# A change to a kernel

A Trainium2 kernel in raw Bass. Each change is traced through the code before it is run; then its result is given, and at the end why.

## The inputs

From the reference program:

~~~python
D_MODEL = 1024
BATCH = 1
SEQ = 512
DEPTH = 2
RET_HEADS = 4
RET_DK = 128
RET_DV = 128
RET_CHUNK = 128
ROPE_BASE = 10000.0
GDN_HEADS = 4
GDN_DK = 128
GDN_DV = 128
GDN_CHUNK = 64
SHORT_CONV = 4
RET_WIDTH = RET_HEADS * RET_DV
GDN_WIDTH = GDN_HEADS * GDN_DV
MIX0_OUT = RET_WIDTH + GDN_WIDTH
MIX0_SPLITS = (RET_HEADS * RET_DK, RET_HEADS * RET_DK, RET_WIDTH, RET_WIDTH,
               GDN_HEADS * GDN_DK, GDN_HEADS * GDN_DK, GDN_WIDTH, GDN_WIDTH,
               GDN_HEADS, GDN_HEADS)
MIX0_IN = sum(MIX0_SPLITS)
D_RNN = D_MODEL
LRU_BLOCKS = 8
LRU_BLOCK = D_RNN // LRU_BLOCKS
LRU_CONV = 4
LRU_C = 8.0
D_FF = ((8 * D_MODEL // 3 + 127) // 128) * 128
FFN_CONV = 3
EPS = 1e-6
N_EVEN = (DEPTH + 1) // 2
N_ODD = DEPTH // 2
HEAD_DIM = 64
SB_HEADS = 8
SWA_HEADS = 8
SWA_KV_HEADS = 2
WINDOW = 128
BLOCK = 128
D_FF_2 = 4 * D_MODEL
ROPE_THETA = 10000.0
NORM_EPS = 1e-6
N_BRANCHES = 2
SB_WIDTH = SB_HEADS * HEAD_DIM
SWA_Q_WIDTH = SWA_HEADS * HEAD_DIM
def setup_inputs(seed=0):
    out = dict(first_inputs(seed))
    for name, value in second_inputs(seed + 1).items():
        if name != "x":
            out[name + "_2"] = value
    return out
def setup_inputs(seed=0):
    import zlib
    import numpy as np
    out = dict(_drawn_inputs(seed))
    spreads = {}
    factors = {'gdn_out_gain': 4.845,
     'lru_b_a': 8.0,
     'lru_b_x': 8.0,
     'ffn_conv_b': 4.536,
     'mix_norm_g_2': 4.674,
     'q_norm_g_2': 8.0,
     'k_norm_g_2': 8.0,
     'sinks_2': 8.0}
    for name, (base, spread) in spreads.items():
        noise = np.random.default_rng([zlib.crc32(name.encode()), seed]).standard_normal(out[name].shape)
        drawn = base * np.exp(spread * noise) if base else spread * noise
        out[name] = __import__('jax').numpy.asarray(drawn.astype(out[name].dtype))
    for name, factor in factors.items():
        out[name] = (out[name] * factor).astype(out[name].dtype)
    return out
~~~

## The kernel

This version passes the check below. Parts that the changes do not touch are left out, as marked.

~~~python
import numpy as np
import concourse.bass as bass
import concourse.mybir as mybir
F32 = mybir.dt.float32
F32R = mybir.dt.float32r
BF16 = mybir.dt.bfloat16
ALU = mybir.AluOpType
ACT = mybir.ActivationFunctionType
AX = mybir.AxisListType
P = 128
T = 512
D = 1024
KT = D // P
TC = T // P
HEADS = 4
DK = 128
# ... lines 17 to 22 left out
LEVELS = 7
# ... lines 24 to 36 left out
    cols, at = {}, 0
# ... lines 38 to 83 left out
ORDER = unit_order()
UNIT = {name: n for n, name in enumerate(ORDER)}
N_UNITS = len(ORDER)
def unit_bank(name):
    kind, *at = name
# ... lines 89 to 95 stand in the diff
EARLY_Y, LATE_Y = (0, 1, 4, 5, 2, 6), (3, 7)
MIX_OUT_BLOCKS = [(m, kk) for m in range(KT) for kk in EARLY_Y] + [(m, kk) for m in range(KT) for kk in LATE_Y]
LATE_BANK = (0, 1, 5, 6, 2, 3, 4, 7)
BANK = {name: unit_bank(name) for name in ORDER}
for _layer in range(LAYERS2):
    for _n, _name in enumerate([_u for _pair in range(4) for _u in between_pairs(_layer, _pair)]):
        BANK[_name] = _n % 2
class Done:
    def __init__(self, sem, plan):
        self.sem, self.plan, self.n = sem, plan, 0
    def mark(self, *event):
        self.n += 1
        self.plan[event] = self.n
        return self.sem, 1
    def at(self, *event):
        return self.sem, self.plan.get(event, 1)
    def now(self):
        return self.sem, self.n
# ... lines 114 to 116 left out
    def mark(self):
        return self.sem, 1
    def at(self, u):
        return self.sem, u + 1
class Arena:
    def __init__(self, nc, name, base):
        self.nc, self.name, self.at = nc, name, base
    def take(self, name, shape, dt=F32):
        size = int(np.prod(shape[1:])) * (2 if dt == BF16 else 4)
        t = self.nc.alloc_sbuf_tensor_at(f"{name}_{self.name}", shape, dt, offset=self.at)
        self.at += -(-size // 32) * 32
        return t
class Kernel:
    def __init__(self, nc, plans, wstream, w_vec, w_con, xT, out):
        self.nc = nc
        self.wstream, self.w_vec, self.w_con, self.xT, self.out = wstream, w_vec, w_con, xT, out
# ... lines 133 to 138 stand in the diff
        self.raw_full = [nc.alloc_semaphore(f"raw_full{s}") for s in range(RAW)]
        self.x_loaded = [nc.alloc_semaphore(f"x_loaded{n}") for n in range(X_PARTS)]
        self.vec_loaded = nc.alloc_semaphore("vec_loaded")
        self.small_loaded = nc.alloc_semaphore("small_loaded")
        self.mix_loaded = nc.alloc_semaphore("mix_loaded")
        self.decay_loaded = nc.alloc_semaphore("decay_loaded")
        self.att_loaded = nc.alloc_semaphore("att_loaded")
        self.out_stored = nc.alloc_semaphore("out_stored")
# ... lines 147 to 156 left out
        self.y_hi = sbuf("y_hi", [P, KT, T], F32R)
# ... lines 158 to 162 left out
        self.sq2 = sbuf("sq", [P, 2, T])
        self.sq = self.sq2[:, 0, :]
        self.eps_col = sbuf("eps_col", [P, 1])
        self.rstd = sbuf("rstd", [P, T])
        self.scale = sbuf("scale", [P, T])
        self.base = arena.at
        self.lru_g = Arena(nc, "k", gates_at).take("lru_g", [P, KT, T])
        self.bank = [nc.alloc_psum_tensor(f"bank{b}", [P, T], F32) for b in range(8)]
        self.ident, self.ones, self.halves = (self.con[:, CON[n][0]:CON[n][0] + P] for n in ("ident", "ones", "halves"))
    def vcol(self, name, i=0, n=1):
        at = VEC[name] + i
        return self.vec[:, at:at + n]
    def const(self, name):
        at, w = CON[name]
        return self.w_con[:, at:at + w]
def mixer_memory(k):
    take = Arena(k.nc, "mix", k.base).take
    k.cos128, k.sin128, k.decay = take("cos", [P, T]), take("sin", [P, T]), take("decay", [P, T])
    k.tri_le, k.levels = take("tri_le", [P, P]), take("levels", [P, LEVELS, P])
    k.col = {n: take(n, [P, HEADS, TC]) for n in ("beta", "g", "gc", "egl", "tail", "kscale")}
    k.t8 = [take(f"t8{i}", [P, TC, HEADS]) for i in range(3)]
    k.neg_a = take("neg_a", [P, HEADS])
# ... lines 185 to 193 stand in the diff
    k.state, k.vnew = take("state", [P, P]), take("vnew", [P, P])
    k.mix_lands = [k.mpad[1][:, 3:], k.mpad[0][:, 3:], k.mpad[2][:, 3:], k.gate_d[:]]
    k.mix_lands += [k.land_r[n][:] for n in (2, 0, 1, 3)]
def ffn_memory(k, arena):
    return ([arena.take(f"fpad{j}", [P, T + 2]) for j in range(2)], [arena.take(f"cv{j}", [P, T]) for j in range(2)])
def lru_memory(k):
    take = Arena(k.nc, "lru", k.base).take
# ... lines 201 to 207 left out
    take = arena.take
# ... lines 209 to 216 left out
    arena.at = shared
# ... lines 218 to 223 left out
    k.rot = Arena(k.nc, "att", k.ssum_at).take("rot", [P, T])
# ... lines 225 to 227 left out
    arena.at = shared
    k.g_t = take("g_t", [P, 2, 2, T])
    k.m_hi, k.m_lo = take("m_hi", [P, KT, T], F32R), take("m_lo", [P, KT, T], F32R)
    arena.at = shared
# ... lines 232 to 237 left out
class Fill:
    def __init__(self, units, piece):
        self.units, self.piece, self.at = list(units), piece, 0
    def part(self, n=1):
        for _ in range(n):
            if self.at < PARTS * len(self.units):
                n_unit, at = divmod(self.at, PARTS)
                self.piece(n_unit, self.units[n_unit], at)
# ... lines 246 to 253 stand in the diff
    for _, j in order:
        next(tasks[j][0], None)
    for steps, *_ in tasks:
        assert next(steps, None) is None
# ... lines 258 to 261 left out
def filling(fill, parts):
    for _ in range(parts - 1):
        fill.part()
# ... lines 265 to 270 left out
    b, at = [(2, 0), (3, 0), (4, 0), (3, T - P)][j]
# ... lines 272 to 276 left out
def ch(x, c):
    return x[:, c * P:c * P + P]
def by_tile(x):
    return x[:].rearrange("p (c i) -> p c i", c=TC)
def pe_program(k):
    pe, bank = k.nc.tensor, k.bank
    act_done, dve_done, unit_done, lo_done = k.act_done, k.dve_done, k.unit_done, k.lo_done
    mark = k.pe_done.mark
# ... lines 285 to 288 left out
        pe.matmul(dst, wh, rh, start=start, stop=False)
        pe.matmul(dst, wh, rl, start=False, stop=False)
        return pe.matmul(dst, wl, rh, start=False, stop=stop)
    def blocks(u, b, ks, xh, xl, K, made=None):
# ... lines 293 to 297 left out
        for kk in ks:
            if made:
                pe.wait_ge(*dve_done.at(*made(kk)))
# ... lines 301 to 317 left out
    def sum_squares(dst, src, stage):
        pe.wait_ge(*dve_done.at("ssum", stage, KT - 1))
        pe.matmul(dst, k.ones, src[:], start=True, stop=True).then_inc(*mark("norm", stage))
# ... lines 321 to 323 left out
    for kk in range(KT):
        pe.wait_ge(*dve_done.at("x", "mix", kk))
# ... lines 326 to 331 left out
    def fill_piece(n, name, at):
        u = UNIT[name]
        blocks(u, BANK[name], range(2 * at, 2 * at + 2), k.x_hi, k.x_lo, KT)
        if at == PARTS - 1:
            emptied[BANK[name]] = (dve_done, ("fill", u))
    first = Fill([("mix", 0, n) for n in range(2, 8)], fill_piece)
    first.part(4)
    pe.wait_ge(*dve_done.at("ba"))
    for c in range(TC):
        mm = pe.transpose(ch(bank[3], c), ch(k.mrot, c), k.ident)
    mm.then_inc(*mark("ba_t"))
    first.part(8)
    pe.wait_ge(k.mix_loaded, 64)
    pe.wait_ge(*dve_done.at("g"))
    g2 = k.col["g"][:].rearrange("p h c -> p (h c)")
# ... lines 347 to 392 stand in the diff
                             3: dve_done.at("pj", hd, 0)}[j])
                if j == 0:
# ... lines 395 to 400 stand in the diff
                mm = pe.matmul(ch(bank[6], c), ch(k.xs, c), ch(k.invT, c), start=True, stop=True)
# ... lines 402 to 415 stand in the diff
        pe.wait_ge(*dve_done.at("invT", hd, LEVELS - 1))
        for c in range(TC):
            pe.matmul(ch(bank[4], c), ch(k.invT, c), ch(k.expg, c), start=True, stop=True)
            mm = pe.matmul(ch(bank[5], c), ch(k.kb, c), ch(k.invT, c), start=True, stop=True)
        mm.then_inc(*mark("uw", hd))
        pe.wait_ge(*dve_done.at("pj", hd, 3))
        for j in range(TC):
            mm = pe.matmul(bank[2][:, j * P:T], k.vt_r[:, j, :], k.pj[:, KEY_AT[j]:KEY_AT[j] + T - j * P],
                           start=j == 0, stop=j == TC - 1)
        mm.then_inc(*mark("ret", hd))
        for c in range(TC):
# ... lines 427 to 440 stand in the diff
    def mix_out_piece(n, name, at):
        u = UNIT[name]
        m, third = divmod(n * PARTS + at, 3)
        b = m % 2
# ... lines 445 to 449 left out
        for i in range(2):
            kk = EARLY_Y[2 * third + i]
            pe.wait_ge(*dve_done.at("mix_y", kk))
# ... lines 453 to 460 left out
    for hd in range(HEADS):
# ... lines 462 to 469 left out
    for four in range(2):
        u = UNIT["mix_out", 6 + four]
        pe.wait_ge(*lo_done.at(u))
        for i, kk in enumerate(LATE_Y):
            pe.wait_ge(*dve_done.at("mix_y", kk))
# ... lines 475 to 510 left out
    for half, between, after in ((0, ("lru_x", 5), [("lru_x", 6), ("lru_x", 7), ("lru_gate", 0)]),
                                 (1, ("lru_gate", 1), [("lru_gate", m) for m in range(2, LRU_TILES)])):
# ... lines 513 to 524 left out
        at = (layer, pair)
# ... lines 526 to 571 left out
        at = (layer, m)
# ... lines 573 to 664 left out
def act_program(k):
    act, bank, vcol = k.nc.scalar, k.bank, k.vcol
    pe_done, act_done, dve_done, unit_done = k.pe_done, k.act_done, k.dve_done, k.unit_done
    hi_done, mark, now = k.hi_done, act_done.mark, act_done.now
# ... lines 669 to 677 left out
    def ln_exp_tables():
        act.preload_act_table_set("natural_log_exp_and_others")
    def inverse_root(dst, src, scale, *event):
        act.activation(dst, src, ACT.Ln, scale=scale, bias=k.eps_col[:]).then_inc(*mark())
        act.wait_ge(*now())
        act.activation(dst, dst, ACT.Exp, scale=-0.5).then_inc(*mark(*event))
# ... lines 684 to 687 left out
    def next_x(stage, m, gain, both_gains=False):
# ... lines 689 to 691 left out
        act.activation(k.sq2[:, m % 2, :], k.h[:, m, :], ACT.Square).then_inc(*mark("h_sq", stage, m))
        if both_gains:
            if m >= 1:
                act.wait_ge(*dve_done.at("ssum2", stage, m - 1))
            act.activation(k.rstd[:], k.h[:, m, :], ACT.Square,
                           scale=vcol("norm_final", m)).then_inc(*mark("h_sq2", stage, m))
# ... lines 698 to 708 left out
    act.dma_start(k.cos128[:], k.const("cos128")).then_inc(k.mix_loaded, 16)
    act.dma_start(k.sin128[:], k.const("sin128")).then_inc(k.mix_loaded, 16)
    act.dma_start(k.tri_le[:], k.const("tri_le")).then_inc(k.mix_loaded, 16)
    act.dma_start(k.levels[:], k.const("levels")).then_inc(k.mix_loaded, 16)
# ... lines 713 to 731 left out
    ln_exp_tables()
# ... lines 733 to 735 left out
    act.activation(k.t8[1][:], k.t8[1][:], ACT.Exp, scale=-1.0).then_inc(*mark())
    act.wait_ge(*now())
    act.activation(k.t8[1][:], k.t8[1][:], ACT.Ln, bias=1.0).then_inc(*mark())
    act.activation(k.neg_a[:], vcol("a_log", 0, HEADS), ACT.Exp).then_inc(*mark("neg_a"))
    first.part(8)
    act.wait_ge(*dve_done.at("tail"))
    act.activation(k.col["egl"][:], bank[7][:, 0:HEADS * TC].rearrange("p (h c) -> p h c", h=HEADS),
# ... lines 743 to 790 stand in the diff
        for c in range(TC):
            fill.part()
# ... lines 793 to 807 stand in the diff
        mixer_head(hd, Fill(more, fill_piece))
    for m in range(KT):
        if m % 4 == 3:
            act.wait_ge(*unit_done.at(UNIT["mix_out", 6 + m // 4]))
            w_split()
        act.wait_ge(*dve_done.at("mix_added", m))
        next_x(("ffn", 0), m, vcol("norm_ffn", m))
    def conv_ffn(layer, next_stage, next_gain, next_at):
        norm(("ffn", layer))
        pad, cv = k.ffn_mem[layer]
        for first, n in FF_GROUPS:
            for i in range(first, first + n):
                for j in range(2):
# ... lines 821 to 826 left out
                    act.activation(cv[j][:], pad[j][:, 2:], ACT.Identity, scale=vcol("ffn_conv", m * 3 + layer * 132 + 2),
                                   bias=vcol("ffn_conv_b", m + layer * 44)).then_inc(*mark("tap", layer, i, j))
                    if j == 0:
                        act.wait_ge(*dve_done.at("conv", layer, i, 0))
                        act.activation(cv[0][:], cv[0][:], ACT.Silu).then_inc(*mark("silu", layer, i))
                act.wait_ge(*dve_done.at("hid", layer, i))
                act.activation(k.y_hi[:, i - first, :], cv[1][:], ACT.Copy).then_inc(*mark("ffn_y", layer, i))
# ... lines 834 to 837 left out
    act.activation(k.c8[:, 0, :], vcol("lru_lambda", 0, LRU_TILES), ACT.Abs).then_inc(*mark())
    act.wait_ge(*now())
    act.activation(k.c8[:, 0, :], k.c8[:, 0, :], ACT.Exp, scale=-1.0).then_inc(*mark())
    act.wait_ge(*now())
    act.activation(k.c8[:, 0, :], k.c8[:, 0, :], ACT.Ln, bias=1.0).then_inc(*mark("lam_log"))
    def lru_x(m):
# ... lines 844 to 847 left out
        act.activation(k.xr[:, m, :], k.lpad[j][:, 3:], ACT.Identity, scale=vcol("lru_conv", m * 4 + 3),
                       bias=vcol("lru_conv_b", m)).then_inc(*mark("lru_tap", m))
        act.wait_ge(*dve_done.at("lru_conv", m))
        act.activation(k.y_hi[:, m, :], k.xr[:, m, :], ACT.Copy).then_inc(*mark("lru_xr", m))
# ... lines 852 to 870 left out
    def lru_decay(first):
        act.wait_ge(*dve_done.at("c8"))
        for m in range(first, first + 2):
# ... lines 874 to 879 left out
            act.activation(k.th[:, j, :], k.rr[:, m % 4, :], ACT.Tanh,
                           scale=k.c8[:, 0, m:m + 1]).then_inc(*mark("lru_tanh", m))
# ... lines 882 to 924 left out
    for dst, name in ((k.negs[:, 0, :], "neg_tri"), (k.negs[:, 1, :], "neg_ones"), (k.masks[:, 0:P], "sb_mask"),
                      (k.masks[:, P:4 * P], "swa_mask"), (k.cos64[:], "cos64"), (k.sin64[:], "sin64")):
# ... lines 927 to 935 left out
        at = (layer, pair)
# ... lines 937 to 964 left out
        at = (layer, m)
# ... lines 966 to 1047 left out
def dve_program(k):
    dve, bank, vcol = k.nc.vector, k.bank, k.vcol
    pe_done, act_done, dve_done, unit_done = k.pe_done, k.act_done, k.dve_done, k.unit_done
    mark, now = dve_done.mark, dve_done.now
    def w_low():
# ... lines 1053 to 1056 left out
        dve.tensor_tensor(k.w_lo[:, u % SPLIT, :], k.raw[:, u % RAW, :], k.w_hi[:, u % SPLIT, :].bitcast(F32),
                          ALU.subtract).then_inc(*k.lo_done.mark())
        k.next_lo += 1
    def next_x(stage, m, gain, both_gains=False):
        dve.wait_ge(*act_done.at("x_hi", stage, m))
        dve.scalar_tensor_tensor(k.x_lo[:, m, :], k.h[:, m, :], gain, k.x_hi[:, m, :].bitcast(F32), ALU.mult,
                                 ALU.subtract).then_inc(*mark("x", stage, m))
        dve.wait_ge(*act_done.at("h_sq", stage, m))
        if m == 0:
            dve.tensor_copy(k.ssum[:], k.sq2[:, 0, :]).then_inc(*mark("ssum", stage, m))
        else:
            dve.wait_ge(*dve_done.at("ssum", stage, m - 1))
            dve.tensor_tensor(k.ssum[:], k.ssum[:], k.sq2[:, m % 2, :], ALU.add).then_inc(*mark("ssum", stage, m))
        if both_gains:
            dve.wait_ge(*act_done.at("h_sq2", stage, m))
            if m == 0:
                dve.tensor_copy(k.ssum2[:], k.rstd[:]).then_inc(*mark("ssum2", stage, m))
            else:
                dve.tensor_tensor(k.ssum2[:], k.ssum2[:], k.rstd[:], ALU.add).then_inc(*mark("ssum2", stage, m))
    def norm(stage):
        dve.wait_ge(*act_done.at("scale", stage))
    def scaled(dst, src, *event):
        return dve.tensor_tensor(dst, src, k.scale[:], ALU.mult).then_inc(*mark(*event))
    def down(units, stage=None, gain=None, gain_at=0, both_gains=False):
        for m, name in enumerate(units):
            u = UNIT[name]
            dve.wait_ge(*unit_done.at(u))
            dve.tensor_tensor(k.h[:, m, :], k.h[:, m, :], bank[BANK[name]][:], ALU.add).then_inc(*mark("added", u))
            w_low()
            if stage:
                next_x(stage, m, k.both_gains[:, m:m + 1] if both_gains else vcol(gain, gain_at + m), both_gains)
    dve.memset(k.eps_col[:], EPS).then_inc(*mark("eps"))
    dve.wait_ge(k.vec_loaded, 16)
    for m in range(KT):
# ... lines 1091 to 1093 left out
        next_x("mix", m, vcol("norm_mix", m))
    norm("mix")
    for j in range(3):
        dve.memset(k.mpad[j][:, 0:3], 0.0).then_inc(*mark())
    def fill_piece(n, name, at):
# ... lines 1099 to 1104 stand in the diff
            dve.wait_ge(*pe_done.at("vr_t", hd - 1))
        if hd > 0 and n in (5, 6):
            dve.wait_ge(*pe_done.at("score", hd - 1, 3))
        dve.wait_ge(*unit_done.at(u))
        scaled(k.mix_lands[n], bank[BANK[name]][:], "fill", u)
        w_low()
    dve.wait_ge(*unit_done.at(UNIT["ba",]))
    scaled(k.mrot[:], bank[BANK["ba",]][:], "ba")
    w_low()
    begun = Fill([("mix", 0, n) for n in range(2)], fill_piece)
    begun.rest()
    first = Fill([("mix", 0, n) for n in range(2, 8)], fill_piece)
    first.part(4)
    dve.wait_ge(*act_done.at("beta"))
    for c in range(TC):
        dve.tensor_tensor(k.t8[0][:, c, :], ch(bank[3], c)[:, HEADS:2 * HEADS], vcol("dt_bias", 0, HEADS),
                          ALU.add).then_inc(*mark("dt"))
    dve.wait_ge(*act_done.at("neg_a"))
    dve.scalar_tensor_tensor(k.t8[2][:], k.t8[0][:], 0.0, k.t8[1][:], ALU.max, ALU.add).then_inc(*mark())
# ... lines 1124 to 1129 left out
    gc_ps = bank[6][:, 0:HEADS * TC].rearrange("p (h c) -> p h c", h=HEADS)
    dve.wait_ge(*pe_done.at("g_sums"))
    dve.tensor_copy(k.col["gc"][:], gc_ps).then_inc(*mark())
    dve.wait_ge(*now())
    dve.tensor_tensor(k.col["tail"][:], gl_ps, k.col["gc"][:], ALU.subtract).then_inc(*mark("tail"))
    dve.wait_ge(*act_done.at("tail"))
    dve.tensor_tensor(k.col["kscale"][:], k.col["kscale"][:], k.col["beta"][:], ALU.mult).then_inc(*mark())
    first.rest()
    dve.wait_ge(k.mix_loaded, 64)
    def scaled_tiles(dst, src, name, hd, *event):
        for c in range(TC):
            dve.tensor_scalar(ch(dst, c), src if src.shape[-1] == P else ch(src, c), k.col[name][:, hd, c:c + 1], None,
# ... lines 1142 to 1195 stand in the diff
                dve.wait_ge(*pe_done.at("qk", hd))
                dve.tensor_tensor(k.dec[:], bank[5][:], k.dec[:], ALU.mult).then_inc(*mark("attn", hd))
# ... lines 1198 to 1241 stand in the diff
        dve.wait_ge(*act_done.at("o_root", hd))
        dve.scalar_tensor_tensor(us[:], bank[7][:], vcol("gdn_gain"), k.rstd[:], ALU.mult, ALU.mult).then_inc(*mark())
        dve.wait_ge(*now())
        dve.tensor_tensor(us[:], us[:], k.mg[:], ALU.mult).then_inc(*mark("o", hd))
        dve.wait_ge(*act_done.at("mix_y", hd + HEADS))
        dve.tensor_tensor(k.y_lo[:, hd + HEADS, :], us[:], k.y_hi[:, hd + HEADS, :].bitcast(F32),
                          ALU.subtract).then_inc(*mark("mix_y", hd + HEADS))
        fill.rest()
    def mix_out_piece(n, name, at):
        m, third = divmod(n * PARTS + at, 3)
        if third == 2:
            dve.wait_ge(*(unit_done.at(UNIT[name]) if at == PARTS - 1 else pe_done.at("mix_begun", m)))
            dve.tensor_tensor(k.h[:, m, :], k.h[:, m, :], bank[m % 2][:], ALU.add).then_inc(*mark("mix_begun", m))
        if at == PARTS - 1:
            w_low()
    for hd in range(HEADS):
# ... lines 1258 to 1261 left out
    for m in range(KT):
# ... lines 1263 to 1265 left out
        dve.tensor_tensor(k.h[:, m, :], k.h[:, m, :], bank[LATE_BANK[m]][:], ALU.add).then_inc(*mark("mix_added", m))
# ... lines 1267 to 1269 left out
    def conv_ffn(layer, next_stage, next_gain, next_at):
# ... lines 1271 to 1274 left out
        for first, n in FF_GROUPS:
            for i in range(first, first + n):
                for j in range(2):
# ... lines 1278 to 1281 left out
                    w0 = m * 3 + layer * 132
                    dve.wait_ge(*act_done.at("tap", layer, i, j))
                    for s in range(2):
                        dve.wait_ge(*now())
                        dve.scalar_tensor_tensor(cv[j][:], pad[j][:, s:s + T], vcol("ffn_conv", w0 + s), cv[j][:],
                                                 ALU.mult, ALU.add).then_inc(*mark("conv", layer, i, j))
                dve.wait_ge(*act_done.at("silu", layer, i))
# ... lines 1289 to 1392 left out
    for kk in range(KT):
# ... lines 1394 to 1396 left out
        at = (layer, pair)
# ... lines 1398 to 1421 left out
    def rope(dst, rot):
        for a in range(0, P, 64):
            lo, hi = slice(a, a + 32), slice(a + 32, a + 64)
            dve.wait_ge(*now())
            dve.tensor_tensor(rot[lo, :], dst[hi, :], k.sin64[hi, :], ALU.mult).then_inc(*mark())
            dve.wait_ge(*now())
            dve.tensor_tensor(rot[hi, :], dst[lo, :], k.sin64[lo, :], ALU.mult).then_inc(*mark())
        dve.wait_ge(*now())
        dve.tensor_tensor(dst[:], dst[:], k.cos64[:], ALU.mult).then_inc(*mark())
        dve.wait_ge(*now())
        return dve.tensor_tensor(dst[:], dst[:], rot[:], ALU.add)
    def window(layer, m):
        at = (layer, m)
# ... lines 1435 to 1468 left out
    def attention(layer):
        def fill_piece(n, name, at):
# ... lines 1471 to 1473 left out
            if name[0] == "merge":
                dst, factor = k.gates[:, name[2], name[3], :], 1.0
            elif name[0] == "kv":
                dst, factor = (k.wk, k.wo)[name[2]], 1.0
            else:
                dst, factor = k.lands[name[3]], 0.125 if name[3] == 0 else 1.0
# ... lines 1480 to 1493 left out
        rope(k.wk, k.rot).then_inc(*mark())
# ... lines 1495 to 1499 left out
    def merge(layer):
        for m in range(KT):
# ... lines 1502 to 1513 left out
            dve.tensor_tensor(g[:, 0, :], g[:, 0, :], g[:, 1, :], ALU.add).then_inc(*mark("merged", layer, m))
            w_low()
            dve.wait_ge(*act_done.at("merged_hi", layer, m))
            dve.tensor_tensor(k.m_lo[:, m, :], g[:, 0, :], k.m_hi[:, m, :].bitcast(F32),
                              ALU.subtract).then_inc(*mark("merged_lo", layer, m))
    for layer in range(LAYERS2):
# ... lines 1520 to 1523 left out
        for g in range(MLP_GROUPS):
            for i in range(KT):
# ... lines 1526 to 1531 left out
                dve.tensor_tensor(k.y_lo[:, i, :], k.rel[:, j, :], k.y_hi[:, i, :].bitcast(F32),
                                  ALU.subtract).then_inc(*mark("mlp_y", layer, g, i))
# ... lines 1534 to 1538 left out
def sp_program(k):
    sp = k.nc.sync
    for u in range(N_UNITS):
        if u == 3:
            sp.wait_ge(k.x_loaded[X_PARTS - 1], 16)
# ... lines 1544 to 1553 stand in the diff
def build(scratch, nc, *args):
    plans = {}
    copies = [scratch.dram_tensor(f"scratch{n}", a.shape, F32, kind="ExternalInput").ap() for n, a in enumerate(args)]
    emit(scratch, plans, *copies)
    emit(nc, plans, *args)
# ... lines 1559 to 1567 left out
    for hd in range(HEADS):
# ... lines 1569 to 1615 left out
def pack_vectors(a):
# ... lines 1617 to 1619 left out
    def taps(x):
        return x.reshape(x.shape[0], -1, P).transpose(2, 1, 0).reshape(P, -1)
# ... lines 1622 to 1639 left out
def constants():
# ... lines 1641 to 1644 left out
    lev = []
# ... lines 1646 to 1662 left out
    for hd in range(HEADS):
# ... lines 1664 to 1685 left out
~~~

## The check

Each version is built for the chip and then run in the instruction-level simulator with its race detector on. The run must end, and the outputs must be finite and agree with the reference within bounds. A version can fail by a data race, a semaphore race, a deadlock, NaN or inf, wrong values, a read of memory that it has not written, or a refusal by the build. The simulator fills memory that was never written with NaN and refuses most reads of bytes that still belong to an earlier tile.

## Change 1, to the kernel above

~~~diff
--- before.py
+++ after.py
@@ -89,7 +89,7 @@
     if kind == "ba":
         return 2
     if kind == "mix" and at[0] == 0:
-        return (0, 1, 4, 5, 0, 1, 4, 0)[at[1]]
+        return (0, 1, 4)[at[1] % 3]
     if kind in ("mix", "merge", "pair", "kv"):
         return at[-1] % 2
     return (2 * at[1] + at[2] if kind == "up" else at[-1]) % 4
@@ -133,6 +133,7 @@
         self.pe_done = Done(nc.alloc_semaphore("pe_done"), plans.setdefault("pe", {}))
         self.act_done = Done(nc.alloc_semaphore("act_done"), plans.setdefault("act", {}))
         self.dve_done = Done(nc.alloc_semaphore("dve_done"), plans.setdefault("dve", {}))
+        self.pool_done = Done(nc.alloc_semaphore("pool_done"), plans.setdefault("pool", {}))
         self.unit_done = Numbered(nc.alloc_semaphore("unit_done"))
         self.hi_done = Numbered(nc.alloc_semaphore("hi_done"))
         self.lo_done = Numbered(nc.alloc_semaphore("lo_done"))
@@ -185,9 +186,12 @@
     k.mpad = [take(f"pad{j}", [P, T + 3]) for j in range(3)]
     k.gate_d = take("gate_d", [P, T])
     k.land_r = [take(f"land_r{j}", [P, T]) for j in range(4)]
-    k.mq, k.mk, k.mv, k.mg, k.mrot = [take(n, [P, T]) for n in ("q", "k", "v", "g", "rot")]
+    k.mq, k.mk, k.mv = [[take(f"{n}{j}", [P, T]) for j in range(2)] for n in ("q", "k", "v")]
     k.vt_r = take("vt_r", [P, TC, P])
     k.pj = take("pj", [P, KEYS])
+    k.mg, k.mrot, k.k_sq = [take(n, [P, T]) for n in ("g", "rot", "k_sq")]
+    k.q_sq = k.sq2[:, 1, :]
+    k.taps = [take("tap", [P, T])[:], k.pj[:, 0:T], k.pj[:, T:2 * T]]
     k.dec, k.decb, k.expg = [take(n, [P, T]) for n in ("dec", "decb", "expg")]
     k.um, k.xs, k.inv, k.invT = [take(n, [P, T]) for n in ("um", "xs", "inv", "invT")]
     k.kb, k.kt = [take(n, [P, T]) for n in ("kb", "kt")]
@@ -246,8 +250,9 @@
                 self.at += 1
     def rest(self):
         self.part(PARTS * len(self.units) - self.at)
+CONV_ORDER = (1, 0, 2)
 def head_shares(hd):
-    return (3, 3, 2, 2, 1) if hd + 1 < HEADS else (2, 2, 1, 1, 1)
+    return (3, 2, 2, 2, 1) if hd + 1 < HEADS else (2, 1, 1, 1, 1)
 def interleave(*tasks):
     order = sorted((first + (last - first) * (i + 1) / n, j)
                    for j, (_, n, first, last) in enumerate(tasks) for i in range(n))
@@ -347,46 +352,57 @@
     pe.matmul(bank[6][:, 0:HEADS * TC], k.tri_le[:], g2, start=True, stop=True)
     pe.matmul(bank[7][:, 0:HEADS * TC], k.ones, g2, start=True, stop=True).then_inc(*mark("g_sums"))
     first.rest()
+    def norm_sums(hd, which):
+        src, b = (k.k_sq[:], 7) if which == "k" else (k.q_sq, 5)
+        pe.wait_ge(*act_done.at(which + "_sq", hd))
+        pe.matmul(bank[b][:], k.ones, src, start=True, stop=True).then_inc(*mark(which + "_sum", hd))
+    pe.wait_ge(*act_done.at("tail"))
+    norm_sums(0, "k")
+    norm_sums(0, "q")
     def mixer_head(hd, fill):
-        share = head_shares(hd)
+        share, following = head_shares(hd), hd + 1 < HEADS
+        mk, mq, mv = k.mk[hd % 2], k.mq[hd % 2], k.mv[hd % 2]
         v_r, q_r, k_r = k.land_r[2], k.land_r[0], k.land_r[1]
+        pe.wait_ge(*act_done.at("q_root", hd))
         for c in range(TC):
             mm = pe.matmul(ch(bank[5], c), k.col["g"][:, hd, c:c + 1].to_broadcast([P, P]), k.tri_le[:], start=True, stop=True)
         mm.then_inc(*mark("g_cols", hd))
-        fill.part(share[0])
         pe.wait_ge(*act_done.at("beta"))
         for c in range(TC):
             mm = pe.matmul(ch(bank[6], c), k.col["beta"][:, hd, c:c + 1].to_broadcast([P, P]), k.ident, start=True, stop=True)
         mm.then_inc(*mark("beta_cols", hd))
-        pe.wait_ge(*act_done.at("k_sq", hd))
-        pe.matmul(bank[3][:], k.ones, k.mrot[:], start=True, stop=True).then_inc(*mark("k_sum", hd))
-        pe.wait_ge(*act_done.at("q_sq", hd))
-        pe.matmul(bank[7][:], k.ones, k.sq, start=True, stop=True).then_inc(*mark("q_sum", hd))
+        fill.part(share[0])
+        pe.wait_ge(*dve_done.at("k_unit", hd))
+        if hd > 0:
+            pe.wait_ge(*act_done.at("ret_root", hd - 1))
+            pe.wait_ge(*dve_done.at("state", hd - 1, TC))
+        for c in range(TC):
+            pe.matmul(ch(bank[4], c), ch(mk, c), ch(mk, c), start=True, stop=True)
+            mm = pe.transpose(ch(bank[3], c), ch(mk, c), k.ident)
+        mm.then_inc(*mark("kk", hd))
         pe.wait_ge(*dve_done.at("fill", UNIT["mix", hd, 4]))
+        if hd > 0:
+            pe.wait_ge(*act_done.at("o_root", hd - 1))
         for c in range(TC):
             mm = pe.transpose(ch(bank[2], c), ch(v_r, c), k.ident)
         mm.then_inc(*mark("vr_t", hd))
         fill.part(share[1])
-        fill.part(share[2])
-        pe.wait_ge(*dve_done.at("k_unit", hd))
+        pe.wait_ge(*dve_done.at("q_unit", hd))
+        pe.wait_ge(*act_done.at("expg", hd))
         for c in range(TC):
-            pe.matmul(ch(bank[4], c), ch(k.mk, c), ch(k.mk, c), start=True, stop=True)
-            mm = pe.transpose(ch(bank[3], c), ch(k.mk, c), k.ident)
-        mm.then_inc(*mark("kk", hd))
-        pe.wait_ge(*dve_done.at("q_unit", hd))
-        for c in range(TC):
-            mm = pe.matmul(ch(bank[5], c), ch(k.mk, c), ch(k.mq, c), start=True, stop=True)
+            mm = pe.matmul(ch(bank[5], c), ch(mk, c), ch(mq, c), start=True, stop=True)
         mm.then_inc(*mark("qk", hd))
         pe.wait_ge(*dve_done.at("um", hd, 0))
         for c in range(TC):
             mm = pe.transpose(ch(bank[6], c), ch(k.um, c), k.ident)
         mm.then_inc(*mark("um_t", hd))
+        fill.part(share[2])
         for lev in range(1, LEVELS):
+            pe.wait_ge(*k.pool_done.at("um", hd, lev))
             pe.wait_ge(*dve_done.at("inv", hd, lev - 1))
             for c in range(TC):
                 mm = pe.matmul(ch(bank[4], c), ch(k.um, c), ch(k.inv, c), start=True, stop=True)
             mm.then_inc(*mark("xs", hd, lev))
-            fill.part(share[3])
             for j in {4: (0,), 5: (1, 2), 6: (3,)}.get(lev, ()):
                 n = T - j * P
                 pe.wait_ge(*{0: dve_done.at("rope", hd), 1: dve_done.at("vb", hd), 2: dve_done.at("attn", hd),
@@ -395,6 +411,9 @@
                     pe.wait_ge(*act_done.at("vr_t", hd))
                 pe.matmul(bank[(2, 3, 5, 2)[j]][:, 0:n], k_r[:, j * P:j * P + P], q_r[:, j * P:T],
                           start=True, stop=True).then_inc(*mark("score", hd, j))
+            if following and lev == LEVELS - 1:
+                norm_sums(hd + 1, "k")
+            fill.part(share[3])
             pe.wait_ge(*act_done.at("xs", hd, lev))
             pe.wait_ge(*dve_done.at("invT", hd, lev - 1))
             for c in range(TC):
@@ -402,14 +421,14 @@
             mm.then_inc(*mark("invT", hd, lev))
             if lev < LEVELS - 1:
                 if lev == 1:
-                    pe.wait_ge(*act_done.at("q_root", hd))
+                    pe.wait_ge(*(dve_done.at("o", hd - 1) if hd > 0 else act_done.at("k_root", hd)))
                 for c in range(TC):
                     mm = pe.matmul(ch(bank[7], c), ch(k.invT, c), ch(k.xs, c), start=True, stop=True)
                 mm.then_inc(*mark("inv", hd, lev))
             if lev == 2:
                 pe.wait_ge(*dve_done.at("kt", hd))
                 for c in range(TC):
-                    mm = pe.transpose(ch(bank[3], c), ch(k.mv, c), k.ident)
+                    mm = pe.transpose(ch(bank[3], c), ch(mv, c), k.ident)
                 mm.then_inc(*mark("v_t", hd))
             if lev < LEVELS - 1:
                 fill.part(share[4])
@@ -427,14 +446,19 @@
             fill.part()
             pe.wait_ge(*act_done.at("wt", hd))
             pe.wait_ge(*dve_done.at("state", hd, c))
-            pe.matmul(bank[6][:, 0:P], ch(k.mk, c), k.state[:], start=True, stop=True).then_inc(*mark("ws", hd, c))
+            pe.matmul(bank[6][:, 0:P], ch(mk, c), k.state[:], start=True, stop=True).then_inc(*mark("ws", hd, c))
+            if c == 0 and following:
+                pe.wait_ge(*act_done.at("k_root", hd + 1))
+            pe.matmul(ch(bank[7], c), k.state[:], ch(mq, c), start=True, stop=False)
             if c == 0:
+                if following:
+                    norm_sums(hd + 1, "q")
                 pe.wait_ge(*act_done.at("ret_sq", hd))
                 pe.matmul(bank[3][:], k.ones, k.sq, start=True, stop=True).then_inc(*mark("ret_sum", hd))
             pe.wait_ge(*dve_done.at("vnew", hd, c))
             pe.matmul(bank[4][:, 0:P], ch(k.kt, c), k.vnew[:], start=True, stop=True).then_inc(*mark("kv", hd, c))
-            pe.matmul(ch(bank[7], c), k.state[:], ch(k.mq, c), start=True, stop=False)
             pe.matmul(ch(bank[7], c), k.vnew[:], ch(k.dec, c), start=False, stop=True).then_inc(*mark("o", hd, c))
+        fill.part()
         pe.wait_ge(*act_done.at("o_sq", hd))
         pe.matmul(bank[2][:], k.ones, k.sq, start=True, stop=True).then_inc(*mark("o_sum", hd))
         fill.rest()
@@ -743,48 +767,71 @@
                    ACT.Exp).then_inc(*mark())
     act.activation(k.col["kscale"][:], k.col["gc"][:], ACT.Exp).then_inc(*mark())
     act.activation(k.col["tail"][:], k.col["tail"][:], ACT.Exp).then_inc(*mark("tail"))
+    def taps(hd, j):
+        dst, w0 = (k.mq, k.mk, k.mv)[j][hd % 2], hd * 4 + j * 16
+        act.wait_ge(*dve_done.at("fill", UNIT["mix", hd, CONV_ORDER.index(j)]))
+        if hd >= 2:
+            act.wait_ge(*dve_done.at("o", hd - 2))
+        if (hd, j) != (0, CONV_ORDER[0]):
+            act.wait_ge(*k.pool_done.at("conv", *((hd, 1) if j == 0 else (hd, 0) if j == 2 else (hd - 1, 2))))
+        act.activation(dst[:], k.mpad[j][:, 3:], ACT.Copy, scale=vcol("gdn_conv", w0 + 3)).then_inc(*mark())
+        for s in range(3):
+            act.activation(k.taps[s], k.mpad[j][:, s:s + T], ACT.Copy,
+                           scale=vcol("gdn_conv", w0 + s)).then_inc(*mark("taps", hd, j))
+    def silu(hd, which):
+        j, x = {"q": (0, k.mq), "k": (1, k.mk), "v": (2, k.mv)}[which]
+        x = x[hd % 2][:]
+        act.wait_ge(*k.pool_done.at("conv", hd, j))
+        act.activation(x, x, ACT.Silu).then_inc(*mark("silu", hd, which))
+        if which != "v":
+            act.wait_ge(*now())
+            act.activation(k.k_sq[:] if which == "k" else k.q_sq, x, ACT.Square).then_inc(*mark(which + "_sq", hd))
+    def norm_root(hd, which):
+        dst, b = (k.k_sq[:], 7) if which == "k" else (k.q_sq, 5)
+        act.wait_ge(*pe_done.at(which + "_sum", hd))
+        inverse_root(dst, bank[b][:], 1.0, which + "_root", hd)
+    for j in CONV_ORDER:
+        taps(0, j)
+    for which in "kqv":
+        silu(0, which)
+    ln_exp_tables()
     first.rest()
+    for which in "kq":
+        norm_root(0, which)
     def mixer_head(hd, fill):
-        share = head_shares(hd)
+        share, following = head_shares(hd), hd + 1 < HEADS
         if hd > 0:
             act.wait_ge(*dve_done.at("pj", hd - 1, 3))
         at = CON["ret_decay"][0] + hd * T
         act.dma_start(k.decay[:], k.w_con[:, at:at + T]).then_inc(k.decay_loaded, 16)
-        ln_exp_tables()
         act.wait_ge(*dve_done.at("dec_log", hd))
         act.activation(k.dec[:], k.dec[:], ACT.Exp).then_inc(*mark("dec", hd))
         act.activation(k.expg[:], bank[5][:], ACT.Exp).then_inc(*mark("expg", hd))
         fill.part(share[0])
-        act.wait_ge(*dve_done.at("conv", hd, 1))
-        act.activation(k.mk[:], k.mk[:], ACT.Silu).then_inc(*mark())
-        act.wait_ge(*now())
-        act.activation(k.mrot[:], k.mk[:], ACT.Square).then_inc(*mark("k_sq", hd))
-        act.wait_ge(*dve_done.at("conv", hd, 0))
-        act.activation(k.mq[:], k.mq[:], ACT.Silu).then_inc(*mark())
-        act.wait_ge(*now())
-        act.activation(k.sq, k.mq[:], ACT.Square).then_inc(*mark("q_sq", hd))
-        act.wait_ge(*dve_done.at("conv", hd, 2))
-        act.activation(k.mv[:], k.mv[:], ACT.Silu).then_inc(*mark("v", hd))
+        act.wait_ge(*dve_done.at("fill", UNIT["mix", hd, 7]))
         act.activation(k.mg[:], k.gate_d[:], ACT.Silu).then_inc(*mark("gate", hd))
         act.activation(k.land_r[3][:], k.land_r[3][:], ACT.Silu).then_inc(*mark("gate_r", hd))
-        fill.part(share[1])
-        ln_exp_tables()
-        act.wait_ge(*pe_done.at("k_sum", hd))
-        inverse_root(k.rstd[:], bank[3][:], 1.0, "k_root", hd)
-        act.wait_ge(*pe_done.at("q_sum", hd))
-        inverse_root(k.sq, bank[7][:], 1.0, "q_root", hd)
         act.wait_ge(*pe_done.at("vr_t", hd))
         act.activation(k.vt_r[:], by_tile(bank[2]), ACT.Copy).then_inc(*mark("vr_t", hd))
+        fill.part(share[1])
         fill.part(share[2])
         for lev in range(1, LEVELS):
             act.wait_ge(*pe_done.at("xs", hd, lev))
             act.activation(k.xs[:], bank[4][:], ACT.Copy).then_inc(*mark("xs", hd, lev))
             fill.part(share[3])
+            if following and lev < 4:
+                taps(hd + 1, CONV_ORDER[lev - 1])
+            if following and lev in (3, 4, 5):
+                silu(hd + 1, "kqv"[lev - 3])
+            if lev == 5:
+                ln_exp_tables()
+            if following and lev == LEVELS - 1:
+                norm_root(hd + 1, "k")
             if lev < LEVELS - 1:
                 fill.part(share[4])
         act.wait_ge(*pe_done.at("uw", hd))
-        act.activation(k.mv[:], bank[4][:], ACT.Copy).then_inc(*mark("us", hd))
-        act.activation(k.mk[:], bank[5][:], ACT.Copy).then_inc(*mark("wt", hd))
+        act.activation(k.mv[hd % 2][:], bank[4][:], ACT.Copy).then_inc(*mark("us", hd))
+        act.activation(k.mk[hd % 2][:], bank[5][:], ACT.Copy).then_inc(*mark("wt", hd))
         act.wait_ge(*pe_done.at("ret", hd))
         act.activation(k.mrot[:], bank[2][:], ACT.Copy).then_inc(*mark("ret", hd))
         act.activation(k.sq, bank[2][:], ACT.Square).then_inc(*mark("ret_sq", hd))
@@ -793,15 +840,18 @@
             if c == 0:
                 act.wait_ge(*pe_done.at("ret_sum", hd))
                 inverse_root(k.rstd[:], bank[3][:], 1.0 / DK, "ret_root", hd)
+                if following:
+                    norm_root(hd + 1, "q")
             if c == TC - 1:
                 act.wait_ge(*dve_done.at("ret", hd))
                 act.activation(k.y_hi[:, hd, :], k.mrot[:], ACT.Copy).then_inc(*mark("mix_y", hd))
+        fill.part()
         act.wait_ge(*pe_done.at("o", hd, TC - 1))
         act.activation(k.sq, bank[7][:], ACT.Square).then_inc(*mark("o_sq", hd))
         act.wait_ge(*pe_done.at("o_sum", hd))
         inverse_root(k.rstd[:], bank[2][:], 1.0 / DK, "o_root", hd)
         act.wait_ge(*dve_done.at("o", hd))
-        act.activation(k.y_hi[:, hd + HEADS, :], k.mv[:], ACT.Copy).then_inc(*mark("mix_y", hd + HEADS))
+        act.activation(k.y_hi[:, hd + HEADS, :], k.mv[hd % 2][:], ACT.Copy).then_inc(*mark("mix_y", hd + HEADS))
         fill.rest()
     for hd in range(HEADS):
         more = [("mix", hd + 1, n) for n in range(8)] if hd + 1 < HEADS else [("mix_out", n) for n in range(6)]
@@ -1099,6 +1149,8 @@
         if at < PARTS - 1:
             return
         u, hd, n = UNIT[name], name[1], name[2]
+        if hd > 0 and n < 3:
+            dve.wait_ge(*act_done.at("taps", hd - 1, CONV_ORDER[n]))
         if hd > 0 and n == 3:
             dve.wait_ge(*act_done.at("gate", hd - 1))
         if hd > 0 and n == 4:
@@ -1142,54 +1194,60 @@
                               ALU.mult).then_inc(*mark(*event))
     def every_tile(x):
         return x.to_broadcast([P, TC, P])
+    def norm_unit(hd, which):
+        dve.wait_ge(*act_done.at(which + "_root", hd))
+        if which == "k":
+            x = k.mk[hd % 2][:]
+            dve.tensor_tensor(x, x, k.k_sq[:], ALU.mult).then_inc(*mark("k_unit", hd))
+        else:
+            x = k.mq[hd % 2][:]
+            dve.scalar_tensor_tensor(x, x, DK ** -0.5, k.q_sq, ALU.mult, ALU.mult).then_inc(*mark("q_unit", hd))
+    norm_unit(0, "k")
+    norm_unit(0, "q")
+    def rope(x, rot, hd):
+        dve.wait_ge(*now())
+        dve.tensor_tensor(rot[0:64, :], x[64:128, :], k.sin128[64:128, :], ALU.mult).then_inc(*mark())
+        dve.wait_ge(*now())
+        dve.tensor_tensor(rot[64:128, :], x[0:64, :], k.sin128[0:64, :], ALU.mult).then_inc(*mark())
+        dve.wait_ge(*now())
+        dve.tensor_tensor(x[:], x[:], k.cos128[:], ALU.mult).then_inc(*mark())
+        dve.wait_ge(*now())
+        dve.tensor_tensor(x[:], x[:], rot[:], ALU.add).then_inc(*mark("rope", hd))
     def mixer_head(hd, fill):
-        share = head_shares(hd)
+        share, following = head_shares(hd), hd + 1 < HEADS
+        mk, mq, us = k.mk[hd % 2], k.mq[hd % 2], k.mv[hd % 2]
         q_r, k_r, g_r = k.land_r[0], k.land_r[1], k.land_r[3]
-        for j, dst in ((1, k.mk), (0, k.mq), (2, k.mv)):
-            w0 = hd * 4 + j * 16
-            dve.tensor_scalar(dst[:], k.mpad[j][:, 3:], vcol("gdn_conv", w0 + 3), None, ALU.mult).then_inc(*mark())
-            for s in range(3):
-                dve.wait_ge(*now())
-                dve.scalar_tensor_tensor(dst[:], k.mpad[j][:, s:s + T], vcol("gdn_conv", w0 + s), dst[:], ALU.mult,
-                                         ALU.add).then_inc(*mark("conv", hd, j))
-            if j == 1:
-                dve.wait_ge(*pe_done.at("g_cols", hd))
-                for c in range(TC):
-                    dve.tensor_scalar(ch(k.dec, c), ch(bank[5], c), k.col["gc"][:, hd, c:c + 1], 0.0, ALU.subtract,
-                                      ALU.min).then_inc(*mark("dec_log", hd))
-                fill.part(share[0])
-        fill.part(share[1])
-        dve.wait_ge(*act_done.at("expg", hd))
+        big_u, um, inv, invT, rot = k.decb, k.um, k.inv, k.invT, k.mrot
+        dve.wait_ge(*pe_done.at("g_cols", hd))
+        for c in range(TC):
+            dve.tensor_scalar(ch(k.dec, c), ch(bank[5], c), k.col["gc"][:, hd, c:c + 1], 0.0, ALU.subtract,
+                              ALU.min).then_inc(*mark("dec_log", hd))
+        fill.part(share[0])
+        dve.wait_ge(*act_done.at("dec", hd))
         dve.wait_ge(*pe_done.at("beta_cols", hd))
-        dve.tensor_tensor(k.decb[:], k.dec[:], bank[6][:], ALU.mult).then_inc(*mark())
+        dve.tensor_tensor(big_u[:], k.dec[:], bank[6][:], ALU.mult).then_inc(*mark())
         dve.wait_ge(*now())
         dve.tensor_tensor(by_tile(k.dec), by_tile(k.dec), every_tile(k.tri_le[:, None, :]), ALU.mult).then_inc(*mark())
-        dve.wait_ge(*act_done.at("k_root", hd))
-        dve.tensor_tensor(k.mk[:], k.mk[:], k.rstd[:], ALU.mult).then_inc(*mark("k_unit", hd))
-        dve.wait_ge(*act_done.at("q_root", hd))
-        dve.scalar_tensor_tensor(k.mq[:], k.mq[:], DK ** -0.5, k.sq, ALU.mult, ALU.mult).then_inc(*mark("q_unit", hd))
-        fill.part(share[2])
-        big_u, um, inv, invT = k.decb, k.um, k.inv, k.invT
-        def level(n):
-            return every_tile(k.levels[:, n:n + 1, :])
         dve.wait_ge(*pe_done.at("kk", hd))
-        dve.tensor_tensor(big_u[:], bank[4][:], k.decb[:], ALU.mult).then_inc(*mark())
+        dve.tensor_tensor(big_u[:], bank[4][:], big_u[:], ALU.mult).then_inc(*mark())
         dve.wait_ge(*now())
-        dve.tensor_tensor(by_tile(um), by_tile(big_u), level(0), ALU.mult).then_inc(*mark("um", hd, 0))
+        dve.tensor_tensor(by_tile(um), by_tile(big_u), every_tile(k.levels[:, 0:1, :]), ALU.mult).then_inc(*mark("um", hd, 0))
         dve.wait_ge(*now())
         dve.tensor_tensor(by_tile(invT), every_tile(k.ident[:, None, :]), by_tile(um),
                           ALU.subtract).then_inc(*mark("invT", hd, 0))
+        fill.part(share[1])
         dve.wait_ge(*pe_done.at("um_t", hd))
-        dve.wait_ge(*dve_done.at("invT", hd, 0))
-        dve.tensor_tensor(by_tile(um), by_tile(big_u), level(1), ALU.mult).then_inc(*mark())
         dve.tensor_tensor(by_tile(inv), every_tile(k.ident[:, None, :]), by_tile(bank[6]),
                           ALU.subtract).then_inc(*mark("inv", hd, 0))
+        fill.part(share[2])
         for lev in range(1, LEVELS):
             fill.part(share[3])
             for j in {4: (0,), 5: (1, 2), 6: (3,)}.get(lev, ()):
                 n = T - j * P
                 dve.wait_ge(*pe_done.at("score", hd, j))
                 dve.wait_ge(k.decay_loaded, 16 * (hd + 1))
+                if following and j == 0:
+                    dve.wait_ge(*k.pool_done.at("conv", hd + 1, 2))
                 dve.tensor_tensor(k.pj[:, KEY_AT[j]:KEY_AT[j] + n], bank[(2, 3, 5, 2)[j]][:, 0:n], k.decay[:, 0:n],
                                   ALU.mult).then_inc(*mark("pj", hd, j))
             if lev == 1:
@@ -1198,44 +1256,39 @@
                 scaled_tiles(k.kb, bank[3][:], "kscale", hd)
                 scaled_tiles(k.kt, bank[3][:], "tail", hd, "kt", hd)
             if lev < LEVELS - 1:
-                dve.wait_ge(*act_done.at("xs", hd, lev))
-                dve.tensor_tensor(by_tile(um), by_tile(big_u), level(lev + 1), ALU.mult).then_inc(*mark())
                 dve.wait_ge(*pe_done.at("inv", hd, lev))
                 dve.tensor_tensor(inv[:], inv[:], bank[7][:], ALU.subtract).then_inc(*mark("inv", hd, lev))
-            dve.wait_ge(*pe_done.at("invT" if lev == LEVELS - 1 else "inv", hd, lev))
+            dve.wait_ge(*pe_done.at("invT", hd, lev))
             dve.tensor_tensor(invT[:], invT[:], bank[6][:], ALU.subtract).then_inc(*mark("invT", hd, lev))
             if lev in (2, 3):
-                rot, x = k.mrot, (q_r, k_r)[lev - 2]
-                dve.wait_ge(*now())
-                dve.tensor_tensor(rot[0:64, :], x[64:128, :], k.sin128[64:128, :], ALU.mult).then_inc(*mark())
-                dve.wait_ge(*now())
-                dve.tensor_tensor(rot[64:128, :], x[0:64, :], k.sin128[0:64, :], ALU.mult).then_inc(*mark())
-                dve.wait_ge(*now())
-                dve.tensor_tensor(x[:], x[:], k.cos128[:], ALU.mult).then_inc(*mark())
-                dve.wait_ge(*now())
-                dve.tensor_tensor(x[:], x[:], rot[:], ALU.add).then_inc(*mark("rope", hd))
+                rope((q_r, k_r)[lev - 2], rot, hd)
             if lev == 4:
                 dve.wait_ge(*pe_done.at("v_t", hd))
-                dve.tensor_tensor(k.mq[:], k.mq[:], k.expg[:], ALU.mult).then_inc(*mark())
+                dve.tensor_tensor(mq[:], mq[:], k.expg[:], ALU.mult).then_inc(*mark())
                 dve.wait_ge(*now())
                 scaled_tiles(k.expg, bank[3][:], "beta", hd, "vb", hd)
             if lev < LEVELS - 1:
                 fill.part(share[4])
         dve.memset(k.state[:], 0.0).then_inc(*mark("state", hd, 0))
-        us, rot = k.mv, k.mrot
         for c in range(TC):
-            fill.part()
+            dve.wait_ge(*act_done.at("us", hd))
             dve.wait_ge(*pe_done.at("ws", hd, c))
             dve.tensor_tensor(k.vnew[:], ch(us, c), bank[6][:, 0:P], ALU.subtract).then_inc(*mark("vnew", hd, c))
-            dve.wait_ge(*pe_done.at("o", hd, c))
+            dve.wait_ge(*pe_done.at("kv", hd, c))
             dve.scalar_tensor_tensor(k.state[:], k.state[:], k.col["egl"][:, hd, c:c + 1], bank[4][:, 0:P], ALU.mult,
                                      ALU.add).then_inc(*mark("state", hd, c + 1))
+            if c == 0 and following:
+                norm_unit(hd + 1, "k")
             if c == 1:
                 dve.wait_ge(*act_done.at("ret_root", hd))
                 dve.tensor_tensor(rot[:], rot[:], k.rstd[:], ALU.mult).then_inc(*mark("ret_scaled", hd))
             if c == 2:
                 dve.wait_ge(*dve_done.at("ret_scaled", hd))
                 dve.tensor_tensor(rot[:], rot[:], g_r[:], ALU.mult).then_inc(*mark("ret", hd))
+            if c == 3 and following:
+                norm_unit(hd + 1, "q")
+            fill.part()
+        fill.part()
         dve.wait_ge(*act_done.at("mix_y", hd))
         dve.tensor_tensor(k.y_lo[:, hd, :], rot[:], k.y_hi[:, hd, :].bitcast(F32),
                           ALU.subtract).then_inc(*mark("mix_y", hd))
@@ -1544,10 +1597,33 @@
         if u >= RAW:
             sp.wait_ge(*k.lo_done.at(u - RAW))
         sp.dma_start(k.raw[:, u % RAW, :], k.wstream[u]).then_inc(k.raw_full[u % RAW], 16)
+def pool_program(k):
+    pool, pe_done, dve_done, mark, now = k.nc.gpsimd, k.pe_done, k.dve_done, k.pool_done.mark, k.pool_done.now
+    def conv(hd, j):
+        dst = (k.mq, k.mk, k.mv)[j][hd % 2]
+        pool.wait_ge(*k.act_done.at("taps", hd, j))
+        for s in range(3):
+            pool.wait_ge(*now())
+            pool.tensor_tensor(dst[:], dst[:], k.taps[s], ALU.add).then_inc(*mark("conv", hd, j))
+    def mask(hd, lev):
+        pool.wait_ge(*(pe_done.at("xs", hd, lev - 1) if lev > 1 else pe_done.at("um_t", hd)))
+        if lev == 1:
+            pool.wait_ge(*dve_done.at("invT", hd, 0))
+        pool.tensor_tensor(by_tile(k.um), by_tile(k.decb), k.levels[:, lev:lev + 1, :].to_broadcast([P, TC, P]),
+                           ALU.mult).then_inc(*mark("um", hd, lev))
+    for j in CONV_ORDER:
+        conv(0, j)
+    for hd in range(HEADS):
+        mask(hd, 1)
+        for lev in range(2, LEVELS):
+            mask(hd, lev)
+            if hd + 1 < HEADS and lev < 5:
+                conv(hd + 1, CONV_ORDER[lev - 2])
 def emit(nc, plans, *args):
     k = Kernel(nc, plans, *args)
     memory(k)
     sp_program(k)
+    pool_program(k)
     pe_program(k)
     act_program(k)
     dve_program(k)
~~~

### Trace

1. The diff in order.
 - `unit_bank`: head 0 units use banks 0, 1, 4 in rotation, so bank 5 is freed.
 - `pool_done` is added.
 - `mixer_memory`: `mq`, `mk`, `mv` become pairs; `k_sq` and `tap` are new; `q_sq` is `sq2[:, 1]`; `taps` lies on `tap` and `pj[0:1024]`.
 - `CONV_ORDER` and new shares.
 - PE: `norm_sums` on banks 7 and 5, moved scores, reordered chunk loop.
 - ACT: taps, silu and roots are run one head ahead.
 - DVE: conv and level masks are removed, units are normed ahead, the state update waits on "kv".
 - Pool: conv adds and masks.

2. Space and operands. Growth is 3x2048 + 2048 (`k_sq`) + 2048 (`tap`) = 10 KiB per partition. The arena base is not printed, so no total can be formed. `pj` spans 512+384+256+128 = 1280 columns if `KEY_AT` is packed, so `pj[:, T:2 * T]` fits. Every new Pool operand is SBUF; no Pool instruction touches PSUM, which the Trainium skill's PSUM page forbids. `ACT.Copy` with a pointer scale is new in the printed lines; the skill's ScalarE page gives ACTIVATE a pointer scale, so it is plausible.

3. Head 0 banks: units 0..7 take 0,1,4,0,1,4,0,1. Unit 3 reuses bank 0, guarded by `emptied` as unit 4 was. `kk(0)` writes bank 4 after `k_unit(0)`, which DVE issues after `first.rest()`, so unit 5 has been read. `norm_sums(0, "k")` writes bank 7 after ACT "tail", which follows ACT's read for "egl" and DVE's "tail" read. Bank 5 has no printed earlier user now.

4. Does conv read the right pad? `mix_lands` puts units 0,1,2 in pads 1,0,2; `CONV_ORDER.index(j)` maps 1,0,2 to 0,1,2. Refill of unit n waits for `taps(hd - 1, CONV_ORDER[n])`, the same pad. The last mark of a repeated event wins in `plan`, so a wait covers all three taps.

5. Is a tap buffer overwritten under Pool? `taps(hd,0)` waits conv(hd,1), `taps(hd,2)` waits conv(hd,0), and `taps(hd,1)` waits conv(hd-1,2). For `pj`, ACT waited for PE "ret" of head hd-1 before `taps(hd+1, ...)`, and DVE's first `pj` write at level 4 waits conv(hd+1,2). Pool waits its own `now()` before each in-place add. Both directions are ordered.

6. Could `taps(hd+1,2)` overwrite `mv` of head hd-1 while DVE still subtracts it into `y_lo`? The explicit wait is only "o" of hd-1, which precedes that subtraction. But taps also waits `fill` of ("mix", hd+1, 2), issued by DVE later, in head hd. VectorE is strict FIFO and its counter has passed the subtraction, so this closes. PE reads of old `mk`, `mq` end before "o_sum", which DVE "o" depends on.

7. Pool masks. `mask(hd,1)` waits "um_t" and "invT" level 0, the two readers of the first `um`. Later masks wait xs(lev-1), the sole reader. PE xs(lev) waits `pool_done.at("um", hd, lev)`. DVE rewrites `decb` and `um` in the next head only after invT level 6, which follows xs 6 and hence Pool's last mask. `levels` is loaded before DVE's `mix_loaded` wait, inherited through DVE's event.

8. Inversion on DVE. The old um multiply and its waits vanish. DVE waits "inv" before updating `inv`, then "invT" before updating `invT`; PE's inv matmul has read `invT` by then. At level 6 there is no inv matmul. Bank 7 at level 1 waits "o" of hd-1 (or `k_root(0)`); later levels wait inv lev-1. The k sum for hd+1 at level 6 follows the inv level 5 wait. Bank 6 is protected by invT lev-1 and inv 0.

9. Removed expg wait on DVE: it now waits "dec", and reads `expg` at level 4. PE qk waits ACT "expg", and DVE waits "qk" at level 1, so the read is ordered. Bank 5 is overwritten by qk only after both its readers.
 The removed "v" event: `v_t` at level 2 reads `mv` after PE waited `q_root(hd)`, which ACT issues after silu v, for head 0 as well as later heads.

10. Chunk loop. c=0: ws, wait `k_root(hd+1)`, start bank 7 columns 0:128, q sum in bank 5 (after "wt", its last reader), ret sum, vnew, kv, then the stop matmul. The start clears bits of the whole bank, but each chunk's group is finished before the next starts; only bits are cleared. DVE overwrites `state` on "kv", and the state matmul on bank 7 comes earlier; the skill's TensorE page says matmuls complete in program order. vnew(c+1) waits ws(c+1), issued after o(c). c=3 ends likewise; the next head's bank 4 waits state(hd,4), bank 3 ret_root, bank 2 o_root. DVE also now waits "us" before reading `mv`.

11. Deadlock over fills. With four parts per unit, all engines count 3+2+2 = 7 before levels, then 9/10, 12/13, 15/16, 18/19, 21/22, 24, then 28, 29, rest. Level 1: taps needs unit 0, done at 5. Level 2 needs unit 1 (8). Level 3 needs unit 2 (12, start of level 2 on DVE). At level 6 DVE's part 24 waits score 3 and unit 5; PE issues score 3 after xs 6 and before its fill, needing only pj 0 of level 4.
 Pool conv(hd+1,2) follows mask 4, which needs xs 3; DVE's level 4 pj then proceeds. ACT at level 3 waits conv(hd+1,0), which needs xs 2 only. No cycle appears.
 Last head: 4 before levels, 14 after level 6, 18 after chunks, 19, rest to 24; the same on all three, and the early y indices belong to heads 0..2.

12. Squares: `q_sq` and `sq` are separate halves. silu(hd+1,"q") at level 4 follows `q_unit(hd)` through xs; `k_sq` at level 3 follows `k_unit(hd)`. ACT roots write in place after the sum matmul has read. Tables are preloaded at level 5, after the last silu and before the next root.

13. The riskiest new access is the early overwrite of the paired `mv`, closed by `dve_done.at("fill", UNIT["mix", hd, CONV_ORDER.index(j)])`. What stays open is the unprinted SBUF total and the pointer scale on Copy. No fault follows from the printed lines; a pass is forecast.

Verdict before the run: it passes the check (chance of passing: 82 in 100).

### Result

The version passed the check. It also gave the right result on a Trainium2 chip.

## Why change 1 passed

A near version failed with a data race:

~~~text
RaceCondition: Single-core race (core 0)
WRITE(pj_mix_99) without proper synchronization with prior op READ(pj_mix_99) which is Pool instruction #26, but this WRITE is only synchronized with Pool instructions through #24.
Prior Instruction I-1067 :  PL TensorTensor wait:S[pool_done]>=20 out=[dt.float32@v1_mix_97_set:[[512, 128], [1, 512]]] in=[dt.float32@v1_mix_97_set:[[512, 128], [1, 512]], dt.float32@pj_mix_99_set:[[1280, 128], [1, 512]]] op=AluOpType.add  update:S[pool_done]++1
[cut]
~~~

From that version to this one:

~~~diff
--- before.py
+++ after.py
@@ -1247,4 +1247,6 @@
                 dve.wait_ge(*pe_done.at("score", hd, j))
                 dve.wait_ge(k.decay_loaded, 16 * (hd + 1))
+                if following and j == 0:
+                    dve.wait_ge(*k.pool_done.at("conv", hd + 1, 2))
                 dve.tensor_tensor(k.pj[:, KEY_AT[j]:KEY_AT[j] + n], bank[(2, 3, 5, 2)[j]][:, 0:n], k.decay[:, 0:n],
                                   ALU.mult).then_inc(*mark("pj", hd, j))
~~~

The easiest place to break is the borrowed memory in `k.taps = [take("tap", [P, T])[:], k.pj[:, 0:T], k.pj[:, T:2 * T]]`. ACT fills it for head hd + 1 during head hd's levels, Pool adds from it, and DVE then writes head hd's scores into `pj` from level 4 on. The line that orders the two is `dve.wait_ge(*k.pool_done.at("conv", hd + 1, 2))`.

The near version lacks only that wait. Its message names a Pool add into `v1` reading the first 512 columns of `pj`, waiting `S[pool_done]>=20`. By count, the marks are 9 for head 0's convs, then masks 1 to 4 and two convs make 19, so this is the 21st: `conv(1, 2)` with s = 1. The write is ordered only through Pool #24, two earlier, which likely is `mask(0, 4)`: PE's `xs` waits it, and DVE waits `score`, issued after `xs`. That chain stops before the conv. The write is likely the j = 0 `pj` multiply.

One wait at j = 0 suffices because the later scores follow on the same DVE queue, and the last mark of "conv" covers all three adds. The deciding rule, that Pool's read must complete before DVE's write, comes from the message.

The trace in hindsight. The forecast was right. Step 5 decided it: it names the borrowed `pj` and "DVE's first `pj` write at level 4 waits conv(hd+1,2)", the very wait the near version lacks.

Step 11 is false in two counts. "needs unit 0, done at 5": with four parts per unit it is done at part 4. "14 after level 6, 18 after chunks, 19": the shares give 4 + 6 + 5 = 15, then 19, then 20. All engines agree, so the no-cycle finding stands.

Step 3 rested on left-out lines for `emptied` and the earlier users of bank 5. The pass settles the unprinted space total and the pointer scale on Copy.

To carry over. When scratch is borrowed from a buffer whose owner writes it later on another engine, check that what the owner's first write waits for covers the last borrowed read; a chain through a neighbouring instruction may stop short of it.
